# Two gated mixing layers: convolution, then window pooling, with RMS norms

A Trainium2 kernel in raw Bass, and a series of changes to it. Each change is traced through the code, then its result is given.

The kernel sends 512 tokens of width 2048 through two layers, each an input projection, a mixing stage with gates and an output projection, with RMS norms and a residual. The sync engine loads weight slabs into the two-slot buffer `raw`; ScalarE writes the rounded part `w_hi`, VectorE the remainder `w_lo`, and TensorE adds three products per tile into eight PSUM banks. The activations are split the same way into `h_hi` and `h_lo`, while GpSimd takes the powers, the layer-norm sums and a remainder of the pooled rows. Slabs are numbered through 31 steps of four, and counting semaphores such as `lo_ready`, `slab_done` and `bank_free` order the engines. Where one engine must wait for its own earlier instruction it does so explicitly, as VectorE does through `dve_done`.

## The inputs

The reference program's inputs, by name, type and shape:

~~~text
x: float32 [1, 512, 2048]
e_norm_pre: float32 [1, 2048]
e_norm_post: float32 [1, 2048]
e_w_in: float32 [1, 2048, 7168]
e_a_conv: float32 [1, 3, 1024]
e_b_conv: float32 [1, 31, 1024]
e_b_conv_bias: float32 [1, 1024]
e_b_ln_g: float32 [1, 1024]
e_b_ln_b: float32 [1, 1024]
e_w_out: float32 [1, 2048, 2048]
o_norm_pre: float32 [1, 2048]
o_norm_post: float32 [1, 2048]
o_w_in: float32 [1, 2048, 4096]
o_c_w: float32 [1, 4, 512, 512]
o_c_b: float32 [1, 4, 512]
o_c_scale: float32 [1, 2048]
o_w_out: float32 [1, 2048, 2048]
~~~

## The kernel

This version passes the check below.

~~~python
from contextlib import ExitStack, contextmanager
import numpy as np
import concourse.bass as bass
from concourse import mybir
F32 = mybir.dt.float32
F32R = mybir.dt.float32r
BF16 = mybir.dt.bfloat16
ALU = mybir.AluOpType
ACT = mybir.ActivationFunctionType
AX = mybir.AxisListType
P = 128
D = 2048
T = 512
TT = T // P
KT = D // P
W_A = D // 2
CB = W_A // P
CONV_A, CONV_B = 3, 31
WINDOWS = (2, 4, 8, 16)
NG = len(WINDOWS)
G_C = D // NG
EPS = 1e-6
SLAB = 2048
SLOTS = 4
RAW = 2
LOOKAHEAD = SLOTS - 1
NBLK = D // T
PAD = 32
E1A = CB
E1B = CB // 2
E1C = CB // 4
E1 = E1A + E1B + E1C
E2 = NBLK
O1V = O1Z = KT // 4
O1C = 1
O2 = NBLK
AT_E2 = E1
AT_O1 = AT_E2 + E2
AT_O1C = AT_O1 + O1V + O1Z
AT_O2 = AT_O1C + O1C
STEPS = AT_O2 + O2
LAST = SLOTS * STEPS
A_X, A_B, A_C, A_Z, B_VAL, B_GATE, B_Z = (n * W_A for n in range(7))
PRE0 = 0
MID = TT
POST1 = 3 * TT
SETS = 4 * TT
TILES_SQUARED = [PRE0 + t for t in range(TT)] + [MID + 2 * t + 1 for t in range(TT)]
VECTORS = (("conv_b", CB * CONV_B), ("conv_a", CB * CONV_A), ("bias_b", CB), ("ln_g", CB),
           ("ln_b", CB), ("c_b", KT), ("c_scale", KT))
AT_VEC = {name: sum(n for _, n in VECTORS[:i]) for i, (name, _) in enumerate(VECTORS)}
NVEC = sum(n for _, n in VECTORS)
class Chain:
    def __init__(self, engine, signal):
        self.engine, self.signal, self.count, self.base = engine, signal, 0, 0
    def link(self, ins):
        self.count += 1
        ins.then_inc(self.signal, 1)
        self.engine.wait_ge(self.signal, self.base + self.count)
    @contextmanager
    def loop(self, first, end, links):
        before = self.count
        with self.engine.Fori(first, end) as i:
            self.base = (i - first) * links if first else i * links
            yield i
        assert self.count == before + links
        self.count, self.base = before + links * (end - first), 0
def build(nc, x, vec, e_pre, e_post, e_in, e_out, o_pre, o_post, o_in, o_cw, o_out, out):
    ctx = ExitStack()
    with ctx:
        def sb(name, shape, dt=F32):
            return ctx.enter_context(nc.sbuf_tensor(name, shape, dt))
        def sem(name):
            return ctx.enter_context(nc.semaphore(name))
        h_hi = sb("h_hi", [P, KT, T], F32R)
        h_lo = sb("h_lo", [P, KT, T], F32R)
        rows = sb("rows", [P, KT, T])
        tok = rows[:, :, :].rearrange("p (t a) c -> p t (a c)", t=TT)
        raw = sb("raw", [P, RAW, SLAB])
        w_hi = sb("w_hi", [P, SLOTS, SLAB], F32R)
        w_lo = sb("w_lo", [P, SLOTS, SLAB], F32R)
        scratch = sb("scratch", [P, KT * T])
        shifted = sb("shifted", [P, 3, PAD + T])
        vecs = sb("vecs", [P, NVEC])
        ident = sb("ident", [P, P])
        ones = sb("ones", [P, P])
        inv_count = sb("inv_count", [P, WINDOWS[-1]])
        minus_half = sb("minus_half", [P, 1])
        junk = sb("junk", [P, 2, T], BF16)
        sumsq = sb("sumsq", [P, SETS, NBLK])
        total = sb("total", [P, SETS])
        meansq = sb("meansq", [P, SETS])
        rstd = sb("rstd", [P, SETS])
        gain_pre = scratch[:, 0:D]
        sig, a_c, csum, mean, vsum, ln_rstd, var, sq, sz0, sz1 = (
            scratch[:, D + n * T:D + (n + 1) * T] for n in range(10))
        sz = (sz0, sz1)
        gain_post, gain_next, resid0, resid1 = (scratch[:, n * D:(n + 1) * D] for n in range(4))
        resid = (resid0, resid1)
        silu_z = scratch[:, :].rearrange("p (j t) -> p j t", j=KT)
        glu, prod = shifted[:, 0, :], shifted[:, 1, :]
        v_row, sum_a, sum_b = (shifted[:, n, :] for n in range(3))
        junk_y = [shifted[:, t // 2, PAD:].bitcast(BF16)[:, t % 2 * T:(t % 2 + 1) * T]
                  for t in range(TT)]
        bank = [ctx.enter_context(nc.psum_tensor(f"bank{b}", [P, T], F32)) for b in range(8)]
        x_mid = nc.dram_tensor("x_mid", [T, D], F32, kind="Internal").ap()
        x_loaded = [sem(f"x_loaded{t}") for t in range(TT)]
        vec_loaded = sem("vec_loaded")
        gain_pre_loaded = sem("gain_pre_loaded")
        gain_end_loaded = sem("gain_end_loaded")
        resid_loaded = [sem(f"resid_loaded{s}") for s in range(2)]
        mid_stored = sem("mid_stored")
        out_stored = sem("out_stored")
        consts_set = sem("consts_set")
        pool_done = sem("pool_done")
        raw_loaded = [sem(f"raw_loaded{s}") for s in range(RAW)]
        hi_ready = sem("hi_ready")
        lo_ready = sem("lo_ready")
        slab_done = sem("slab_done")
        acc_ready = sem("acc_ready")
        bank_free = [sem(f"bank_free{b}") for b in range(8)]
        transposed = sem("transposed")
        stat_ready = sem("stat_ready")
        squared = sem("squared")
        mean_squared = sem("mean_squared")
        rstd_ready = sem("rstd_ready")
        normed = sem("normed")
        h_hi_ready = sem("h_hi_ready")
        dve_done = sem("dve_done")
        seeded_b = sem("seeded_b")
        seeded_a = sem("seeded_a")
        conv_done = sem("conv_done")
        csum_ready = sem("csum_ready")
        vsum_ready = sem("vsum_ready")
        ln_rstd_ready = sem("ln_rstd_ready")
        ln_scaled = sem("ln_scaled")
        ln_silu = sem("ln_silu")
        gated = sem("gated")
        u_hi_ready = sem("u_hi_ready")
        u_lo_ready = sem("u_lo_ready")
        y_squared = sem("y_squared")
        x_mid_ready = sem("x_mid_ready")
        z_scaled = sem("z_scaled")
        v_used = sem("v_used")
        pool_hi_ready = sem("pool_hi_ready")
        pool_lo_ready = sem("pool_lo_ready")
        out_ready = sem("out_ready")
        def f32(ap):
            return ap.bitcast(F32)
        def col(name, n, step=1):
            return vecs[:, bass.ds(n * step + AT_VEC[name], 1)]
        def tap(name, c, taps, j):
            return vecs[:, bass.ds(c * taps + (AT_VEC[name] + j), 1)]
        def tile(n):
            if isinstance(n, int):
                return rows[:, n, :]
            return rows[:, bass.ds(n, 1), :].rearrange("p a t -> p (a t)")
        def done(n):
            return n + SLOTS
        def uses4(b, part, n=0):
            stat = 1 if b < 6 else 0
            return {"start": 0, "stat": TT, "mid": TT + stat, "map": 2 * TT + stat}[part] + n
        def part4(ap, j):
            return ap[:, j * T:(j + 1) * T]
        block = ctx.enter_context(nc.Block())
        @block.sync
        def _(sp):
            sp.dma_start(gain_pre, e_pre.to_broadcast([P, D])).then_inc(gain_pre_loaded, 16)
            def load(slot, src, n=None):
                if n is not None:
                    sp.wait_ge(lo_ready, n - (RAW - 1))
                dst = raw[:, slot % RAW, :].rearrange("p (k c) -> p k c", c=src.shape[-1])
                sp.dma_start(dst, src).then_inc(raw_loaded[slot % RAW], 16)
            def columns(w, first):
                return w.rearrange("(k p) n -> p k n", p=P)[:, :, bass.ds(first, P)]
            def block_part(w, nb, q):
                v = w.rearrange("(k p) n -> p k n", p=P)
                return v[:, q * KT // 4:(q + 1) * KT // 4, bass.ds(nb * T, T)]
            E1A_ORDER = (B_GATE, B_VAL, A_C, A_X)
            for q, kind in enumerate(E1A_ORDER):
                load(q, columns(e_in, kind), q if q >= RAW else None)
                if q == RAW - 1:
                    sp.dma_start(vecs[:, :], vec).then_inc(vec_loaded, 16)
            with sp.Fori(0, E1A - 1) as i:
                for q, kind in enumerate(E1A_ORDER):
                    load(q, columns(e_in, i * P + (P + kind)), i * SLOTS + (SLOTS + q))
            with sp.Fori(0, E1B) as i:
                for q, kind in enumerate((A_B, A_Z, A_B + P, A_Z + P)):
                    load(q, columns(e_in, i * (2 * P) + kind), i * SLOTS + (E1A * SLOTS + q))
            with sp.Fori(0, E1C) as i:
                for q in range(SLOTS):
                    load(q, columns(e_in, i * (4 * P) + (B_Z + q * P)),
                         i * SLOTS + ((E1A + E1B) * SLOTS + q))
            def token_major_loads(w, step, gains, rows_in, u_tiles):
                for q in range(SLOTS):
                    load(q, block_part(w, 0, q), step * SLOTS + q)
                sp.wait_ge(u_lo_ready, u_tiles)
                for dst, src in gains:
                    sp.dma_start(dst, src.to_broadcast([P, D])).then_inc(gain_end_loaded, 16)
                for t in range(2):
                    sp.dma_start(resid[t], rows_in[t * P:(t + 1) * P, :])\
                        .then_inc(resid_loaded[t], 16)
                with sp.Fori(1, NBLK) as nb:
                    for q in range(SLOTS):
                        load(q, block_part(w, nb, q), nb * SLOTS + (step * SLOTS + q))
            token_major_loads(e_out, AT_E2, ((gain_post, e_post), (gain_next, o_pre)), x, KT)
            with sp.Fori(0, O1V + O1Z) as g:
                for q in range(SLOTS):
                    load(q, columns(o_in, g * (4 * P) + q * P), g * SLOTS + (AT_O1 * SLOTS + q))
            for g in range(NG):
                load(g, o_cw[g].rearrange("(k p) n -> p k n", p=P), AT_O1C * SLOTS + g)
            token_major_loads(o_out, AT_O2, ((gain_post, o_post),), x_mid, 2 * KT)
            for t in range(TT):
                sp.wait_ge(out_ready, 4 * t + 4)
                sp.dma_start(out[t * P:(t + 1) * P, :], tok[:, t, :]).then_inc(out_stored, 16)
            sp.wait_ge(out_stored, 16 * TT)
        @block.gpsimd
        def _(pool):
            for b in range(8):
                pool.sem_inc(bank_free[b], 1)
            pool.sem_inc(gated, 2)
            pool.sem_inc(v_used, 1)
            nc.gpsimd.memset(ident[:, :], 0.0).then_inc(pool_done, 1)
            pool.wait_ge(pool_done, 1)
            nc.gpsimd.affine_select(out=ident[:, :], in_=ident[:, :], compare_op=ALU.not_equal,
                                    fill=1.0, base=0, pattern=[[-1, P]],
                                    channel_multiplier=1).then_inc(consts_set, 1)
            nc.gpsimd.memset(minus_half[:, :], -0.5).then_inc(consts_set, 1)
            nc.gpsimd.memset(ones[:, :], 1.0).then_inc(consts_set, 1)
            nc.gpsimd.memset(shifted[:, :, 0:PAD], 0.0).then_inc(consts_set, 1)
            nc.gpsimd.memset(csum, 0.0).then_inc(consts_set, 1)
            nc.gpsimd.memset(vsum, 0.0).then_inc(consts_set, 1)
            for n in range(WINDOWS[-1]):
                nc.gpsimd.memset(inv_count[:, n:n + 1], 1.0 / (n + 1)).then_inc(consts_set, 1)
            pool.wait_ge(consts_set, 6)
            def powers(first, count):
                for n in range(first, first + count):
                    pool.wait_ge(mean_squared, n + 1)
                    nc.gpsimd.tensor_tensor(rstd[:, n:n + 1], meansq[:, n:n + 1],
                                            minus_half[:, :], ALU.pow).then_inc(rstd_ready, 1)
            powers(PRE0, TT)
            for c in range(CB):
                pool.wait_ge(conv_done, c + 1)
                nc.gpsimd.tensor_tensor(csum, csum, tile(c + CB), ALU.add)\
                    .then_inc(csum_ready, 1)
                pool.wait_ge(csum_ready, c + 1)
            pool.wait_ge(bank_free[4], uses4(4, "stat") + 2)
            for c in range(CB):
                nc.gpsimd.tensor_tensor(tile(c + CB), tile(c + CB), mean, ALU.subtract)\
                    .then_inc(pool_done, 1)
                pool.wait_ge(pool_done, c * 2 + 2)
                nc.gpsimd.tensor_tensor(sq, tile(c + CB), tile(c + CB), ALU.mult)\
                    .then_inc(pool_done, 1)
                pool.wait_ge(pool_done, c * 2 + 3)
                nc.gpsimd.tensor_tensor(vsum, vsum, sq, ALU.add).then_inc(vsum_ready, 1)
                pool.wait_ge(vsum_ready, c + 1)
            pool.wait_ge(bank_free[5], uses4(5, "stat") + 2)
            nc.gpsimd.tensor_tensor(ln_rstd, var, minus_half[:, 0:1].to_broadcast([P, T]),
                                    ALU.pow).then_inc(ln_rstd_ready, 1)
            powers(MID, 2 * TT)
            for k in range(KT):
                pool.wait_ge(pool_hi_ready, k + 1)
                nc.gpsimd.tensor_tensor(h_lo[:, k, :], rows[:, k, :], f32(h_hi[:, k, :]),
                                        ALU.subtract).then_inc(pool_lo_ready, 1)
            powers(POST1, TT)
        @block.tensor
        def _(pe):
            pe.sem_inc(slab_done, SLOTS)
            pe.wait_ge(consts_set, 3)
            def product(dst, w, m, first, last):
                nc.tensor.matmul(dst, w[0], m[0], start=first, stop=False)
                nc.tensor.matmul(dst, w[0], m[1], start=False, stop=False)
                return nc.tensor.matmul(dst, w[1], m[0], start=False, stop=last)
            def weights(slot, k, width):
                return (w_hi[:, slot, k * width:(k + 1) * width],
                        w_lo[:, slot, k * width:(k + 1) * width])
            def operand(k, first=0, width=T):
                return h_hi[:, k, first:first + width], h_lo[:, k, first:first + width]
            def feature_major(step):
                for q in range(SLOTS):
                    pe.wait_ge(lo_ready, step * SLOTS + (q + 1))
                    pe.wait_ge(bank_free[q], step + 1)
                    for k in range(KT):
                        last = product(bank[q][:, :], weights(q, k, P), operand(k),
                                       k == 0, k == KT - 1)
                    last.then_inc(slab_done, 1)
            def transposes(part, t, row):
                n = t + (TT if part == "mid" else 0)
                for j in range(4):
                    pe.wait_ge(normed, 4 * n + j + 1)
                    pe.wait_ge(bank_free[4 + j], uses4(4 + j, part, t) + 1)
                    for i in range(4):
                        k = 4 * j + i
                        last = nc.tensor.transpose(bank[4 + j][:, i * P:(i + 1) * P],
                                                   row[:, k * P:(k + 1) * P], ident[:, :])
                    last.then_inc(transposed, 1)
            def h_split(part):
                for b in range(4, 8):
                    pe.wait_ge(bank_free[b], uses4(b, part, TT) + 1)
            for t in range(TT):
                transposes("start", t, tok[:, t, :])
            h_split("start")
            with pe.Fori(0, E1A + 1) as i:
                feature_major(i)
            pe.wait_ge(csum_ready, CB)
            pe.wait_ge(bank_free[4], uses4(4, "stat") + 1)
            nc.tensor.matmul(bank[4][:, :], ones[:, :], csum, start=True, stop=True)\
                .then_inc(stat_ready, 1)
            with pe.Fori(E1A + 1, E1A + 3) as i:
                feature_major(i)
            pe.wait_ge(vsum_ready, CB)
            pe.wait_ge(bank_free[5], uses4(5, "stat") + 1)
            nc.tensor.matmul(bank[5][:, :], ones[:, :], vsum, start=True, stop=True)\
                .then_inc(stat_ready, 1)
            with pe.Fori(E1A + 3, E1) as i:
                feature_major(i)
            def token_major(step, extra, u_first):
                for q in range(SLOTS):
                    pe.wait_ge(lo_ready, step * SLOTS + (q + 1))
                    for kk in range(4):
                        k = 4 * q + kk
                        pe.wait_ge(u_lo_ready, u_first + k + 1)
                        for t in range(TT):
                            if k == 0:
                                pe.wait_ge(bank_free[t], step + (1 + extra))
                            last = product(bank[t][:, :], operand(k, t * P, P),
                                           weights(q, kk, T), k == 0, k == KT - 1)
                            if k == KT - 1 and t < TT - 1:
                                last.then_inc(acc_ready, 1)
                    last.then_inc(slab_done, 1)
            def token_major_last(step, extra, between):
                for t in range(TT):
                    pe.wait_ge(bank_free[t], step + 1 + extra)
                    for q in range(SLOTS):
                        if t == 0:
                            pe.wait_ge(lo_ready, step * SLOTS + q + 1)
                        for kk in range(4):
                            k = 4 * q + kk
                            last = product(bank[t][:, :], operand(k, t * P, P),
                                           weights(q, kk, T), k == 0, k == KT - 1)
                        if t == TT - 1:
                            last.then_inc(slab_done, 1)
                    if t < TT - 1:
                        last.then_inc(acc_ready, 1)
                    between(t)
            def mid_transposes(t):
                if t > 0:
                    transposes("mid", t - 1, resid[(t - 1) % 2])
            with pe.Fori(0, NBLK - 1) as nb:
                token_major(nb + AT_E2, 0, 0)
            token_major_last(AT_E2 + NBLK - 1, 0, mid_transposes)
            mid_transposes(TT)
            h_split("mid")
            with pe.Fori(AT_O1, AT_O1C) as i:
                feature_major(i)
            for g in range(NG):
                half = 0 if g % 2 else 4
                pe.wait_ge(lo_ready, AT_O1C * SLOTS + g + 1)
                for k in range(4):
                    pe.wait_ge(pool_lo_ready, 4 * g + k + 1)
                    for m in range(4):
                        b = half + m
                        if k == 0:
                            used = uses4(b, "map", g // 2) if half else AT_O1C + g // 2
                            pe.wait_ge(bank_free[b], used + 1)
                        w = (w_hi[:, g, k * T + m * P:k * T + (m + 1) * P],
                             w_lo[:, g, k * T + m * P:k * T + (m + 1) * P])
                        last = product(bank[b][:, :], w, operand(4 * g + k), k == 0, k == 3)
                last.then_inc(slab_done, 1)
            with pe.Fori(0, NBLK - 1) as nb:
                token_major(nb + AT_O2, 1, KT)
            token_major_last(AT_O2 + NBLK - 1, 1, lambda t: None)
        @block.scalar
        def _(act):
            for t in range(TT):
                act.dma_start(tok[:, t, :], x[t * P:(t + 1) * P, :]).then_inc(x_loaded[t], 16)
            def split(slot, n, turn):
                act.wait_ge(raw_loaded[slot % RAW], turn * 16 + 16)
                act.wait_ge(slab_done, done(n - SLOTS) + 1)
                nc.scalar.activation(w_hi[:, slot, :], raw[:, slot % RAW, :], ACT.Copy)\
                    .then_inc(hi_ready, 1)
            def split_ahead(step, q):
                a = q + LOOKAHEAD
                split(a % SLOTS, step * SLOTS + a, step * (SLOTS // RAW) + a // RAW)
            def squares(src, n, by):
                for j in range(4):
                    by(j)
                    count = 4 * TILES_SQUARED.index(n) + j
                    if count >= 2:
                        act.wait_ge(squared, count - 1)
                    nc.scalar.activation(junk[:, j % 2, :], part4(src, j), ACT.Square,
                                         accum_out=sumsq[:, n, j:j + 1]).then_inc(squared, 1)
            def h_rounded(n, t):
                for j in range(4):
                    act.wait_ge(transposed, 4 * n + j + 1)
                    nc.scalar.activation(
                        h_hi[:, 4 * j:4 * j + 4, t * P:(t + 1) * P],
                        bank[4 + j][:, :].rearrange("p (k c) -> p k c", c=P), ACT.Copy)\
                        .then_inc(h_hi_ready, 1)
            for t in range(TT):
                act.wait_ge(x_loaded[t], 16)
                squares(tok[:, t, :], PRE0 + t, lambda j: None)
                if t > 0:
                    h_rounded(t - 1, t - 1)
            split(0, 0, 0)
            h_rounded(TT - 1, TT - 1)
            split(1, 1, 0)
            split(2, 2, 1)
            act.wait_ge(vec_loaded, 16)
            with act.Fori(0, E1A) as c:
                split_ahead(c, 0)
                act.wait_ge(slab_done, done(c * SLOTS + 1))
                act.wait_ge(bank_free[1], c + 1)
                nc.scalar.activation(sig, bank[0][:, :], ACT.Sigmoid).then_inc(bank_free[0], 1)
                split_ahead(c, 1)
                act.wait_ge(bank_free[1], c + 2)
                nc.scalar.activation(tile(c + CB), glu[:, PAD - CONV_B + 1:PAD - CONV_B + 1 + T],
                                     ACT.Identity, bias=col("bias_b", c),
                                     scale=tap("conv_b", c, CONV_B, 0)).then_inc(seeded_b, 1)
                split_ahead(c, 2)
                act.wait_ge(slab_done, done(c * SLOTS + 3))
                act.wait_ge(bank_free[3], c + 1)
                nc.scalar.activation(a_c, bank[2][:, :], ACT.Copy).then_inc(bank_free[2], 1)
                split_ahead(c, 3)
                act.wait_ge(bank_free[3], c + 2)
                nc.scalar.activation(tile(c), prod[:, PAD - CONV_A + 1:PAD - CONV_A + 1 + T],
                                     ACT.Identity, bias=0.0,
                                     scale=tap("conv_a", c, CONV_A, 0)).then_inc(seeded_a, 1)
            def gate(q, step, n, buf):
                act.wait_ge(slab_done, done(step * SLOTS + (q + 1)))
                act.wait_ge(gated, n + 1)
                nc.scalar.activation(sz[buf], bank[q][:, :], ACT.Silu)\
                    .then_inc(bank_free[q], 1)
            def e1b(i):
                split_ahead(i + E1A, 0)
                split_ahead(i + E1A, 1)
                gate(1, i + E1A, i * 2, 0)
                split_ahead(i + E1A, 2)
                split_ahead(i + E1A, 3)
                gate(3, i + E1A, i * 2 + 1, 1)
            e1b(0)
            act.wait_ge(stat_ready, 1)
            nc.scalar.activation(mean, bank[4][:, :], ACT.Copy, scale=1.0 / W_A)\
                .then_inc(bank_free[4], 1)
            with act.Fori(1, E1B) as i:
                e1b(i)
            with act.Fori(0, E1C) as i:
                for q in range(SLOTS):
                    split_ahead(i + (E1A + E1B), q)
                    gate(q, i + (E1A + E1B), i * 4 + (CB + q), q % 2)
                    c = i * 4 + q
                    act.wait_ge(ln_scaled, c + 1)
                    nc.scalar.activation(tile(c + CB), tile(c + CB), ACT.Silu,
                                         bias=col("ln_b", c), scale=col("ln_g", c))\
                        .then_inc(ln_silu, 1)
            act.wait_ge(slab_done, done(E1 * SLOTS))
            for k in range(KT):
                act.wait_ge(gated, 2 + k + 1)
                nc.scalar.activation(h_hi[:, k, :], rows[:, k, :], ACT.Copy)\
                    .then_inc(u_hi_ready, 1)
            def y_squares(t, step, first, layer, sets, nb):
                if t < TT - 1:
                    act.wait_ge(acc_ready, first * (TT - 1) + (layer * NBLK * (TT - 1) + t + 1))
                else:
                    act.wait_ge(slab_done, done(step * SLOTS + SLOTS))
                nc.scalar.activation(junk_y[t], bank[t][:, :], ACT.Square,
                                     accum_out=sumsq[:, sets[t], bass.ds(nb, 1)])\
                    .then_inc(y_squared, 1)
            def blocks(at, layer, sets):
                with act.Fori(0, NBLK - 1) as nb:
                    for q in range(SLOTS):
                        split_ahead(nb + at, q)
                    for t in range(TT):
                        y_squares(t, nb + at, nb, layer, sets, nb)
                split_ahead(at + NBLK - 1, 0)
            mid_sets = [MID + 2 * t for t in range(TT)]
            blocks(AT_E2, 0, mid_sets)
            end = AT_E2 + NBLK - 1
            def mid_norm(t):
                y_squares(t, end, NBLK - 1, 0, mid_sets, NBLK - 1)
                squares(tok[:, t, :], MID + 2 * t + 1,
                        lambda j: act.wait_ge(x_mid_ready, 4 * t + j + 1))
                act.dma_start(x_mid[t * P:(t + 1) * P, :], tok[:, t, :]).then_inc(mid_stored, 16)
            def mid_rounded(t):
                h_rounded(TT + t, t)
                if t + 2 < TT:
                    act.dma_start(resid[t % 2], x[(t + 2) * P:(t + 3) * P, :])\
                        .then_inc(resid_loaded[t % 2], 16)
            mid_norm(0)
            mid_norm(1)
            mid_rounded(0)
            mid_norm(2)
            mid_rounded(1)
            split_ahead(end, 1)
            split_ahead(end, 2)
            mid_norm(3)
            mid_rounded(2)
            mid_rounded(3)
            split_ahead(end, 3)
            with act.Fori(0, O1V) as g:
                for q in range(SLOTS):
                    split_ahead(g + AT_O1, q)
                    act.wait_ge(slab_done, done(g * SLOTS + (AT_O1 * SLOTS + q + 1)))
                    act.wait_ge(v_used, g * 4 + (q + 1))
                    nc.scalar.activation(v_row[:, PAD:], bank[q][:, :], ACT.Copy)\
                        .then_inc(bank_free[q], 1)
            with act.Fori(0, O1Z) as g:
                for q in range(SLOTS):
                    split_ahead(g + (AT_O1 + O1V), q)
                    act.wait_ge(slab_done, done(g * SLOTS + ((AT_O1 + O1V) * SLOTS + q + 1)))
                    nc.scalar.activation(silu_z[:, bass.ds(g * 4 + q, 1), :].rearrange("p a t -> p (a t)"),
                                         bank[q][:, :], ACT.Silu).then_inc(bank_free[q], 1)
            def u_rounded(g):
                for m in range(4):
                    j = 4 * g + m
                    b = m if g % 2 else 4 + m
                    used = AT_O1C + g // 2 if g % 2 else uses4(b, "map", g // 2)
                    act.wait_ge(bank_free[b], used + 2)
                    nc.scalar.activation(h_hi[:, j, :], rows[:, j, :], ACT.Copy)\
                        .then_inc(u_hi_ready, 1)
            act.wait_ge(slab_done, done(AT_O1C * SLOTS))
            act.wait_ge(v_used, KT + 1)
            for g in range(NG):
                for k in range(4 * g, 4 * g + 4):
                    nc.scalar.activation(h_hi[:, k, :], rows[:, k, :], ACT.Copy)\
                        .then_inc(pool_hi_ready, 1)
                split_ahead(AT_O1C, g)
                if g > 0:
                    u_rounded(g - 1)
            u_rounded(NG - 1)
            post_sets = [POST1 + t for t in range(TT)]
            blocks(AT_O2, 1, post_sets)
            for t in range(TT):
                y_squares(t, AT_O2 + NBLK - 1, NBLK - 1, 1, post_sets, NBLK - 1)
                if t in (1, 2):
                    act.wait_ge(out_ready, 4 * t)
                    act.dma_start(resid[(t + 1) % 2], x_mid[(t + 1) * P:(t + 2) * P, :])\
                        .then_inc(resid_loaded[(t + 1) % 2], 16)
        @block.vector
        def _(dve):
            chain = Chain(dve, dve_done)
            def split(slot, n):
                dve.wait_ge(hi_ready, n + 1)
                nc.vector.tensor_tensor(w_lo[:, slot, :], raw[:, slot % RAW, :],
                                        f32(w_hi[:, slot, :]), ALU.subtract)\
                    .then_inc(lo_ready, 1)
            def split_ahead(step, q):
                a = q + LOOKAHEAD
                split(a % SLOTS, step * SLOTS + a)
            def mean_square(n):
                chain.link(nc.vector.reduce_sum(total[:, n:n + 1], sumsq[:, n, :], AX.X))
                nc.vector.tensor_scalar(meansq[:, n:n + 1], total[:, n:n + 1], 1.0 / D, EPS,
                                        ALU.mult, ALU.add).then_inc(mean_squared, 1)
            def scaled(dst, src, n, gain):
                dve.wait_ge(rstd_ready, n + 1)
                for j in range(4):
                    nc.vector.scalar_tensor_tensor(
                        out=part4(dst, j), in0=part4(src, j), scalar=rstd[:, n:n + 1],
                        in1=part4(gain, j), op0=ALU.mult, op1=ALU.mult).then_inc(normed, 1)
            def h_rest(n, t):
                for j in range(4):
                    dve.wait_ge(h_hi_ready, 4 * n + j + 1)
                    at = (slice(None), slice(4 * j, 4 * j + 4), slice(t * P, (t + 1) * P))
                    nc.vector.tensor_tensor(
                        h_lo[at], bank[4 + j][:, :].rearrange("p (k c) -> p k c", c=P),
                        f32(h_hi[at]), ALU.subtract).then_inc(bank_free[4 + j], 1)
            dve.wait_ge(gain_pre_loaded, 16)
            for t in range(TT):
                dve.wait_ge(squared, 4 * t + 4)
                mean_square(PRE0 + t)
                scaled(tok[:, t, :], tok[:, t, :], PRE0 + t, gain_pre)
                if t > 0:
                    h_rest(t - 1, t - 1)
            split(0, 0)
            h_rest(TT - 1, TT - 1)
            split(1, 1)
            split(2, 2)
            def convolve(c, taps, row, width, name, first, last):
                dst = tile(c + CB) if name == "conv_b" else tile(c)
                for j in range(first, last):
                    at = PAD - width + 1 + j
                    ins = nc.vector.scalar_tensor_tensor(
                        out=dst, in0=row[:, at:at + T], scalar=tap(name, c, width, j), in1=dst,
                        op0=ALU.mult, op1=ALU.add)
                    if taps is not None and j == width - 1:
                        ins.then_inc(taps, 1)
                    else:
                        chain.link(ins)
            dve.wait_ge(vec_loaded, 16)
            dve.wait_ge(consts_set, 6)
            with chain.loop(0, E1A, CONV_B - 2 + CONV_A - 1) as c:
                split_ahead(c, 0)
                split_ahead(c, 1)
                dve.wait_ge(slab_done, done(c * SLOTS + 2))
                dve.wait_ge(bank_free[0], c + 2)
                nc.vector.tensor_tensor(glu[:, PAD:], bank[1][:, :], sig, ALU.mult)\
                    .then_inc(bank_free[1], 1)
                dve.wait_ge(bank_free[1], c + 2)
                dve.wait_ge(seeded_b, c + 1)
                convolve(c, conv_done, glu, CONV_B, "conv_b", 1, 11)
                split_ahead(c, 2)
                convolve(c, conv_done, glu, CONV_B, "conv_b", 11, 21)
                split_ahead(c, 3)
                dve.wait_ge(slab_done, done(c * SLOTS + 4))
                dve.wait_ge(bank_free[2], c + 2)
                nc.vector.tensor_tensor(prod[:, PAD:], bank[3][:, :], a_c, ALU.mult)\
                    .then_inc(bank_free[3], 1)
                convolve(c, conv_done, glu, CONV_B, "conv_b", 21, CONV_B)
                dve.wait_ge(bank_free[3], c + 2)
                dve.wait_ge(seeded_a, c + 1)
                convolve(c, None, prod, CONV_A, "conv_a", 1, CONV_A)
            def e1b(i):
                step = i + E1A
                for q in range(SLOTS):
                    c = i * 2 + q // 2
                    split_ahead(step, q)
                    if q % 2 == 0:
                        dve.wait_ge(slab_done, done(step * SLOTS + (q + 1)))
                        nc.vector.tensor_tensor(tile(c), tile(c), bank[q][:, :], ALU.mult)\
                            .then_inc(bank_free[q], 1)
                    else:
                        dve.wait_ge(bank_free[q - 1], step + 2)
                        dve.wait_ge(bank_free[q], step + 2)
                        nc.vector.tensor_tensor(tile(c), tile(c), sz[q // 2], ALU.mult)\
                            .then_inc(gated, 1)
            with dve.Fori(0, E1B - 1) as i:
                e1b(i)
            dve.wait_ge(stat_ready, 2)
            nc.vector.tensor_scalar(var, bank[5][:, :], 1.0 / W_A, EPS, ALU.mult, ALU.add)\
                .then_inc(bank_free[5], 1)
            e1b(E1B - 1)
            dve.wait_ge(ln_rstd_ready, 1)
            with dve.Fori(0, E1C) as i:
                for q in range(SLOTS):
                    c = i * 4 + q
                    nc.vector.tensor_tensor(tile(c + CB), tile(c + CB), ln_rstd, ALU.mult)\
                        .then_inc(ln_scaled, 1)
                    split_ahead(i + (E1A + E1B), q)
                    dve.wait_ge(ln_silu, c + 1)
                    dve.wait_ge(bank_free[q], i + (E1A + E1B + 2))
                    nc.vector.tensor_tensor(tile(c + CB), tile(c + CB), sz[q % 2], ALU.mult)\
                        .then_inc(gated, 1)
            def u_rest(j, n):
                dve.wait_ge(u_hi_ready, n + 1)
                nc.vector.tensor_tensor(h_lo[:, j, :], rows[:, j, :], f32(h_hi[:, j, :]),
                                        ALU.subtract).then_inc(u_lo_ready, 1)
            for k in range(KT):
                u_rest(k, k)
            def y_gained(t, nb, count):
                dve.wait_ge(y_squared, count + (t + 1))
                nc.vector.tensor_tensor(tok[:, t, bass.ds(nb * T, T)], bank[t][:, :],
                                        gain_post[:, bass.ds(nb * T, T)], ALU.mult)\
                    .then_inc(bank_free[t], 1)
            def blocks(at, layer):
                with dve.Fori(0, NBLK - 1) as nb:
                    for q in range(SLOTS):
                        split_ahead(nb + at, q)
                    for t in range(TT):
                        y_gained(t, nb, nb * TT + layer * NBLK * TT)
                split_ahead(at + NBLK - 1, 0)
            def added(t, n, layer, used, ready):
                y_gained(t, NBLK - 1, (layer * NBLK + NBLK - 1) * TT)
                mean_square(n)
                dve.wait_ge(bank_free[t], used + 2)
                dve.wait_ge(rstd_ready, n + 1)
                dve.wait_ge(resid_loaded[t % 2], 16 * (2 * layer + t // 2 + 1))
                for j in range(4):
                    nc.vector.scalar_tensor_tensor(
                        out=part4(tok[:, t, :], j), in0=part4(tok[:, t, :], j),
                        scalar=rstd[:, n:n + 1], in1=part4(resid[t % 2], j),
                        op0=ALU.mult, op1=ALU.add).then_inc(ready, 1)
            dve.wait_ge(gain_end_loaded, 32)
            blocks(AT_E2, 0)
            end = AT_E2 + NBLK - 1
            def mid_norm(t):
                added(t, MID + 2 * t, 0, end, x_mid_ready)
                dve.wait_ge(squared, 4 * (TT + t) + 4)
                mean_square(MID + 2 * t + 1)
                scaled(resid[t % 2], tok[:, t, :], MID + 2 * t + 1, gain_next)
            mid_norm(0)
            mid_norm(1)
            h_rest(TT + 0, 0)
            mid_norm(2)
            h_rest(TT + 1, 1)
            split_ahead(end, 1)
            split_ahead(end, 2)
            mid_norm(3)
            h_rest(TT + 2, 2)
            h_rest(TT + 3, 3)
            split_ahead(end, 3)
            dve.wait_ge(mid_stored, 16 * TT)
            for g, window in enumerate(WINDOWS):
                for q in range(SLOTS):
                    j = 4 * g + q
                    split_ahead(AT_O1 + g, q)
                    dve.wait_ge(bank_free[q], AT_O1 + g + 2)
                    src, step = v_row, 1
                    while step < window:
                        dst = sum_a if src is not sum_a else sum_b
                        chain.link(nc.vector.tensor_tensor(
                            dst[:, PAD:], src[:, PAD:], src[:, PAD - step:PAD - step + T],
                            ALU.add))
                        src, step = dst, 2 * step
                    start = src[:, PAD:PAD + window]
                    rest = slice(PAD + window, PAD + T)
                    nc.vector.scalar_tensor_tensor(
                        out=rows[:, j, window:], in0=src[:, rest], scalar=1.0 / window,
                        in1=v_row[:, rest], op0=ALU.mult, op1=ALU.subtract)
                    chain.link(nc.vector.tensor_tensor(start, start, inv_count[:, 0:window],
                                                       ALU.mult))
                    nc.vector.tensor_tensor(rows[:, j, 0:window], start,
                                            v_row[:, PAD:PAD + window], ALU.subtract)\
                        .then_inc(v_used, 1)
            with dve.Fori(0, O1Z) as g:
                for q in range(SLOTS):
                    split_ahead(g + (AT_O1 + O1V), q)
                    dve.wait_ge(bank_free[q], g + (AT_O1 + O1V + 2))
                    z = silu_z[:, bass.ds(g * 4 + q, 1), :].rearrange("p a t -> p (a t)")
                    nc.vector.tensor_scalar(z, z, col("c_scale", g * 4 + q), None, ALU.mult)\
                        .then_inc(z_scaled, 1)
            def group(g):
                dve.wait_ge(slab_done, done(AT_O1C * SLOTS + g + 1))
                for m in range(4):
                    j, b = 4 * g + m, (m if g % 2 else 4 + m)
                    nc.vector.scalar_tensor_tensor(
                        out=rows[:, j, :], in0=bank[b][:, :], scalar=col("c_b", j),
                        in1=silu_z[:, j, :], op0=ALU.add, op1=ALU.mult)\
                        .then_inc(bank_free[b], 1)
                for j in range(4 * g, 4 * g + 4):
                    u_rest(j, KT + j)
            dve.wait_ge(z_scaled, KT)
            for g in range(NG):
                split_ahead(AT_O1C, g)
                if g > 0:
                    group(g - 1)
            group(NG - 1)
            dve.wait_ge(gain_end_loaded, 48)
            blocks(AT_O2, 1)
            for t in range(TT):
                added(t, POST1 + t, 1, AT_O2 + NBLK, out_ready)
def kernel(**inputs):
    import concourse.bacc as bacc
    from concourse.bass_utils import run_bass_kernel_spmd
    conv_b = np.asarray(inputs["e_b_conv"]).reshape(CONV_B, CB, P).transpose(2, 1, 0)
    conv_a = np.asarray(inputs["e_a_conv"]).reshape(CONV_A, CB, P).transpose(2, 1, 0)
    packed = [conv_b.reshape(P, -1), conv_a.reshape(P, -1)]
    for name, tiles in (("e_b_conv_bias", CB), ("e_b_ln_g", CB), ("e_b_ln_b", CB),
                        ("o_c_b", KT), ("o_c_scale", KT)):
        packed.append(np.asarray(inputs[name]).reshape(tiles, P).T)
    arrays = {
        "x": np.asarray(inputs["x"]).reshape(T, D),
        "vec": np.concatenate(packed, axis=1),
        "e_pre": np.asarray(inputs["e_norm_pre"]),
        "e_post": np.asarray(inputs["e_norm_post"]),
        "e_in": np.asarray(inputs["e_w_in"])[0],
        "e_out": np.asarray(inputs["e_w_out"])[0],
        "o_pre": np.asarray(inputs["o_norm_pre"]),
        "o_post": np.asarray(inputs["o_norm_post"]),
        "o_in": np.asarray(inputs["o_w_in"])[0],
        "o_cw": np.asarray(inputs["o_c_w"])[0],
        "o_out": np.asarray(inputs["o_w_out"])[0],
    }
    arrays = {name: np.ascontiguousarray(a) for name, a in arrays.items()}
    nc = bacc.Bacc("TRN2", target_bir_lowering=False, num_devices=1,
                   dynamic_dma_scratch_size=1024)
    aps = [nc.dram_tensor(name, a.shape, F32, kind="ExternalInput").ap()
           for name, a in arrays.items()]
    result = nc.dram_tensor("out", (T, D), F32, kind="ExternalOutput").ap()
    build(nc, *aps, result)
    got = run_bass_kernel_spmd(nc, [arrays], core_ids=[0]).results[0]["out"]
    return got.reshape(inputs["x"].shape)
~~~

## The check

Each version is built for the chip and then run in the instruction-level simulator with its race detector on. The run must end, and the outputs must be finite and agree with the reference within bounds. A version can fail by a data race (a PSUM bank conflict among them), a semaphore race, a deadlock, NaN or inf, wrong values, a read of memory that it has not written, or a refusal by the build. The simulator fills memory that was never written with NaN and refuses most reads of bytes that still belong to an earlier tile.

## Change 1, to the kernel above

~~~diff
--- before.py
+++ after.py
@@ -126,6 +126,7 @@
         rstd_ready = sem("rstd_ready")
         normed = sem("normed")
         h_hi_ready = sem("h_hi_ready")
+        h_lo_ready = sem("h_lo_ready")
         dve_done = sem("dve_done")
         seeded_b = sem("seeded_b")
         seeded_a = sem("seeded_a")
@@ -350,7 +351,7 @@
                 token_major(nb + AT_E2, 0, 0)
             token_major_last(AT_E2 + NBLK - 1, 0, mid_transposes)
             mid_transposes(TT)
-            h_split("mid")
+            pe.wait_ge(h_lo_ready, 8 * TT)
             with pe.Fori(AT_O1, AT_O1C) as i:
                 feature_major(i)
             for g in range(NG):
~~~

The change declares a semaphore `h_lo_ready` and makes the tensor engine wait for it, in place of `h_split("mid")`, before the second layer's input projection. Two things are to be checked: whether increments of `h_lo_ready` bring it to `8 * TT`, and whether that wait places every mid-layer write of `h_lo` by `h_rest` before the first matmul of `feature_major` that reads it.

`h_rest` ends each write of `h_lo` with `.then_inc(bank_free[4 + j], 1)`: 16 increments per layer, all to banks 4 to 7. No `then_inc` and no `sem_inc` names `h_lo_ready`, so it holds 0 at `pe.wait_ge(h_lo_ready, 8 * TT)`, which asks for 32.

When TensorE arrives there, 18 steps are finished and `slab_done` is 4 + 72 = 76. ScalarE makes its first `split_ahead(g + AT_O1, q)` and then waits for `slab_done` 77, which only `feature_major(18)` supplies. VectorE waits for `bank_free[0]` to reach 20; it holds 1 + 14 + 4 = 19, and the next increment is ScalarE's copy into `v_row`. With `lo_ready` at 76, the sync engine waits for 77 before slab 78. GpSimd waits for `pool_hi_ready` 1, which ScalarE gives after that loop. Every one of them depends on TensorE.

As for the order of `h_lo`, `feature_major` itself waits only for `lo_ready` and banks 0 to 3. The new wait is never passed, so no matmul of the second layer's input projection runs: a deadlock.

Verdict: it deadlocks.

Result: the version deadlocked.

~~~text
DeadlockException: Deadlock detected!
simulate(): machine quiescent with 29 timeline(s) still parked — deadlock:
  core 0 I-1834: parked on SemWait { wait: SyncWait { sync_type: semaphore, id: 134, ant_name: Some("h_lo_ready"), wait_mode: sem_ge_imm, wait_value: Some(32), wait_reg: None }, receive_overhead_ns: 12 }
  core 0 I-3406: parked on SemWait { wait: SyncWait { sync_type: semaphore, id: 117, ant_name: Some("slab_done"), wait_mode: sem_ge_reg, wait_value: None, wait_reg: Some("Activation_tmp_3402") }, receive_overhead_ns: 4 }
  core 0 I-4526: parked on SemWait { wait: SyncWait { sync_type: semaphore, id: 119, ant_name: Some("bank_free0"), wait_mode: sem_ge_imm, wait_value: Some(20), wait_reg: None }, receive_overhead_ns: 7 }
[cut]
~~~

## Change 2, to the kernel above

~~~diff
--- before.py
+++ after.py
@@ -45,7 +45,6 @@
 MID = TT
 POST1 = 3 * TT
 SETS = 4 * TT
-TILES_SQUARED = [PRE0 + t for t in range(TT)] + [MID + 2 * t + 1 for t in range(TT)]
 VECTORS = (("conv_b", CB * CONV_B), ("conv_a", CB * CONV_A), ("bias_b", CB), ("ln_g", CB),
            ("ln_b", CB), ("c_b", KT), ("c_scale", KT))
 AT_VEC = {name: sum(n for _, n in VECTORS[:i]) for i, (name, _) in enumerate(VECTORS)}
@@ -86,7 +85,7 @@
         ones = sb("ones", [P, P])
         inv_count = sb("inv_count", [P, WINDOWS[-1]])
         minus_half = sb("minus_half", [P, 1])
-        junk = sb("junk", [P, 2, T], BF16)
+        junk = sb("junk", [P, T], BF16)
         sumsq = sb("sumsq", [P, SETS, NBLK])
         total = sb("total", [P, SETS])
         meansq = sb("meansq", [P, SETS])
@@ -100,8 +99,6 @@
         silu_z = scratch[:, :].rearrange("p (j t) -> p j t", j=KT)
         glu, prod = shifted[:, 0, :], shifted[:, 1, :]
         v_row, sum_a, sum_b = (shifted[:, n, :] for n in range(3))
-        junk_y = [shifted[:, t // 2, PAD:].bitcast(BF16)[:, t % 2 * T:(t % 2 + 1) * T]
-                  for t in range(TT)]
         bank = [ctx.enter_context(nc.psum_tensor(f"bank{b}", [P, T], F32)) for b in range(8)]
         x_mid = nc.dram_tensor("x_mid", [T, D], F32, kind="Internal").ap()
         x_loaded = [sem(f"x_loaded{t}") for t in range(TT)]
@@ -126,6 +123,7 @@
         rstd_ready = sem("rstd_ready")
         normed = sem("normed")
         h_hi_ready = sem("h_hi_ready")
+        h_lo_ready = sem("h_lo_ready")
         dve_done = sem("dve_done")
         seeded_b = sem("seeded_b")
         seeded_a = sem("seeded_a")
@@ -172,6 +170,8 @@
                 dst = raw[:, slot % RAW, :].rearrange("p (k c) -> p k c", c=src.shape[-1])
                 sp.dma_start(dst, src).then_inc(raw_loaded[slot % RAW], 16)
             def columns(w, first):
+                if not isinstance(first, int):
+                    first = sp.snap(first)
                 return w.rearrange("(k p) n -> p k n", p=P)[:, :, bass.ds(first, P)]
             def block_part(w, nb, q):
                 v = w.rearrange("(k p) n -> p k n", p=P)
@@ -181,9 +181,9 @@
                 load(q, columns(e_in, kind), q if q >= RAW else None)
                 if q == RAW - 1:
                     sp.dma_start(vecs[:, :], vec).then_inc(vec_loaded, 16)
-            with sp.Fori(0, E1A - 1) as i:
+            with sp.Fori(1, E1A) as c:
                 for q, kind in enumerate(E1A_ORDER):
-                    load(q, columns(e_in, i * P + (P + kind)), i * SLOTS + (SLOTS + q))
+                    load(q, columns(e_in, c * P + kind), c * SLOTS + q)
             with sp.Fori(0, E1B) as i:
                 for q, kind in enumerate((A_B, A_Z, A_B + P, A_Z + P)):
                     load(q, columns(e_in, i * (2 * P) + kind), i * SLOTS + (E1A * SLOTS + q))
@@ -294,12 +294,9 @@
                         last = nc.tensor.transpose(bank[4 + j][:, i * P:(i + 1) * P],
                                                    row[:, k * P:(k + 1) * P], ident[:, :])
                     last.then_inc(transposed, 1)
-            def h_split(part):
-                for b in range(4, 8):
-                    pe.wait_ge(bank_free[b], uses4(b, part, TT) + 1)
             for t in range(TT):
                 transposes("start", t, tok[:, t, :])
-            h_split("start")
+            pe.wait_ge(h_lo_ready, 4 * TT)
             with pe.Fori(0, E1A + 1) as i:
                 feature_major(i)
             pe.wait_ge(csum_ready, CB)
@@ -350,7 +347,7 @@
                 token_major(nb + AT_E2, 0, 0)
             token_major_last(AT_E2 + NBLK - 1, 0, mid_transposes)
             mid_transposes(TT)
-            h_split("mid")
+            pe.wait_ge(h_lo_ready, 8 * TT)
             with pe.Fori(AT_O1, AT_O1C) as i:
                 feature_major(i)
             for g in range(NG):
@@ -383,12 +380,9 @@
                 a = q + LOOKAHEAD
                 split(a % SLOTS, step * SLOTS + a, step * (SLOTS // RAW) + a // RAW)
             def squares(src, n, by):
-                for j in range(4):
+                for j in range(NBLK):
                     by(j)
-                    count = 4 * TILES_SQUARED.index(n) + j
-                    if count >= 2:
-                        act.wait_ge(squared, count - 1)
-                    nc.scalar.activation(junk[:, j % 2, :], part4(src, j), ACT.Square,
+                    nc.scalar.activation(junk[:, :], part4(src, j), ACT.Square,
                                          accum_out=sumsq[:, n, j:j + 1]).then_inc(squared, 1)
             def h_rounded(n, t):
                 for j in range(4):
@@ -463,7 +457,7 @@
                     act.wait_ge(acc_ready, first * (TT - 1) + (layer * NBLK * (TT - 1) + t + 1))
                 else:
                     act.wait_ge(slab_done, done(step * SLOTS + SLOTS))
-                nc.scalar.activation(junk_y[t], bank[t][:, :], ACT.Square,
+                nc.scalar.activation(junk[:, :], bank[t][:, :], ACT.Square,
                                      accum_out=sumsq[:, sets[t], bass.ds(nb, 1)])\
                     .then_inc(y_squared, 1)
             def blocks(at, layer, sets):
~~~

The change gives all squaring activations one `junk` buffer without the `squared` waits, replaces `h_split` by waits on a new `h_lo_ready`, snaps column offsets and renumbers a load loop. Two things are to be checked: whether successive writes of `junk` by `squares` and `y_squares` are ordered as the race detector requires, and whether increments bring `h_lo_ready` to `4 * TT` and `8 * TT`.

`squares` writes `junk[:, :]`, one `[P, T]` buffer, for j = 0 to 3. On the first tile `by` is `lambda j: None`, so no wait stands between the Square of j = 0 and that of j = 1. `act.wait_ge(x_loaded[t], 16)` precedes both and covers only the load. Each Square increments `squared`, but ScalarE no longer waits for it. Within `blocks`, the `y_squares` of neighbouring t also share `junk`, separated only by TensorE's `acc_ready` or `slab_done`. The second Square of tile 0 therefore overwrites `junk` with nothing establishing that the first has finished: a data race. Nothing reads `junk` and each `accum_out` has its own column, so this overlap alone would do a chip no harm.

`h_lo_ready` is a second fault: no line increments it, and TensorE asks for 16 and later 32. It comes later in the run. TensorE reaches the first wait after the start transposes, which need `normed`, and VectorE gives that only after `squared` reaches 4. The two racing Squares lie before that point. The snapped offsets and the renumbered loop leave columns and counts unchanged.

Verdict: it fails with a data race.

Result: the version failed with a data race.

~~~text
RaceCondition: Single-core race (core 0)
WRITE(junk) without proper synchronization with prior op WRITE(junk) which is Activation instruction #5, but this WRITE is only synchronized with Activation instructions through #0.
Prior Instruction I-2717 : ACT Activation wait:S[x_loaded0]>=16 out=[dt.bfloat16@junk_set:[[512, 128], [1, 512]], dt.float32@sumsq_set:[[64, 128], [1, 1]]] in=[dt.float32@rows_set:[[8192, 128], [1, 512]], 0, 1, 0] func=ActivationFunctionType.Square  update:S[squared]++1
Current Instruction I-2718 : ACT Activation out=[dt.bfloat16@junk_set:[[512, 128], [1, 512]], dt.float32@sumsq_set+1:[[64, 128], [1, 1]]] in=[dt.float32@rows_set+512:[[8192, 128], [1, 512]], 0, 1, 0] func=ActivationFunctionType.Square  update:S[squared]++1
~~~

## Change 3, to the kernel above

~~~diff
--- before.py
+++ after.py
@@ -45,7 +45,6 @@
 MID = TT
 POST1 = 3 * TT
 SETS = 4 * TT
-TILES_SQUARED = [PRE0 + t for t in range(TT)] + [MID + 2 * t + 1 for t in range(TT)]
 VECTORS = (("conv_b", CB * CONV_B), ("conv_a", CB * CONV_A), ("bias_b", CB), ("ln_g", CB),
            ("ln_b", CB), ("c_b", KT), ("c_scale", KT))
 AT_VEC = {name: sum(n for _, n in VECTORS[:i]) for i, (name, _) in enumerate(VECTORS)}
@@ -86,7 +85,7 @@
         ones = sb("ones", [P, P])
         inv_count = sb("inv_count", [P, WINDOWS[-1]])
         minus_half = sb("minus_half", [P, 1])
-        junk = sb("junk", [P, 2, T], BF16)
+        junk = sb("junk", [P, T], BF16)
         sumsq = sb("sumsq", [P, SETS, NBLK])
         total = sb("total", [P, SETS])
         meansq = sb("meansq", [P, SETS])
@@ -100,8 +99,6 @@
         silu_z = scratch[:, :].rearrange("p (j t) -> p j t", j=KT)
         glu, prod = shifted[:, 0, :], shifted[:, 1, :]
         v_row, sum_a, sum_b = (shifted[:, n, :] for n in range(3))
-        junk_y = [shifted[:, t // 2, PAD:].bitcast(BF16)[:, t % 2 * T:(t % 2 + 1) * T]
-                  for t in range(TT)]
         bank = [ctx.enter_context(nc.psum_tensor(f"bank{b}", [P, T], F32)) for b in range(8)]
         x_mid = nc.dram_tensor("x_mid", [T, D], F32, kind="Internal").ap()
         x_loaded = [sem(f"x_loaded{t}") for t in range(TT)]
@@ -126,6 +123,7 @@
         rstd_ready = sem("rstd_ready")
         normed = sem("normed")
         h_hi_ready = sem("h_hi_ready")
+        h_lo_ready = sem("h_lo_ready")
         dve_done = sem("dve_done")
         seeded_b = sem("seeded_b")
         seeded_a = sem("seeded_a")
@@ -294,12 +292,9 @@
                         last = nc.tensor.transpose(bank[4 + j][:, i * P:(i + 1) * P],
                                                    row[:, k * P:(k + 1) * P], ident[:, :])
                     last.then_inc(transposed, 1)
-            def h_split(part):
-                for b in range(4, 8):
-                    pe.wait_ge(bank_free[b], uses4(b, part, TT) + 1)
             for t in range(TT):
                 transposes("start", t, tok[:, t, :])
-            h_split("start")
+            pe.wait_ge(h_lo_ready, 4 * TT)
             with pe.Fori(0, E1A + 1) as i:
                 feature_major(i)
             pe.wait_ge(csum_ready, CB)
@@ -350,7 +345,7 @@
                 token_major(nb + AT_E2, 0, 0)
             token_major_last(AT_E2 + NBLK - 1, 0, mid_transposes)
             mid_transposes(TT)
-            h_split("mid")
+            pe.wait_ge(h_lo_ready, 8 * TT)
             with pe.Fori(AT_O1, AT_O1C) as i:
                 feature_major(i)
             for g in range(NG):
@@ -383,12 +378,9 @@
                 a = q + LOOKAHEAD
                 split(a % SLOTS, step * SLOTS + a, step * (SLOTS // RAW) + a // RAW)
             def squares(src, n, by):
-                for j in range(4):
+                for j in range(NBLK):
                     by(j)
-                    count = 4 * TILES_SQUARED.index(n) + j
-                    if count >= 2:
-                        act.wait_ge(squared, count - 1)
-                    nc.scalar.activation(junk[:, j % 2, :], part4(src, j), ACT.Square,
+                    nc.scalar.activation(junk[:, :], part4(src, j), ACT.Square,
                                          accum_out=sumsq[:, n, j:j + 1]).then_inc(squared, 1)
             def h_rounded(n, t):
                 for j in range(4):
@@ -463,7 +455,7 @@
                     act.wait_ge(acc_ready, first * (TT - 1) + (layer * NBLK * (TT - 1) + t + 1))
                 else:
                     act.wait_ge(slab_done, done(step * SLOTS + SLOTS))
-                nc.scalar.activation(junk_y[t], bank[t][:, :], ACT.Square,
+                nc.scalar.activation(junk[:, :], bank[t][:, :], ACT.Square,
                                      accum_out=sumsq[:, sets[t], bass.ds(nb, 1)])\
                     .then_inc(y_squared, 1)
             def blocks(at, layer, sets):
~~~

The change sends the discarded output of every squaring activation to one `junk` buffer without the `squared` waits, and replaces `h_split` by waits on a new semaphore `h_lo_ready`. Two things are to be checked: whether increments bring `h_lo_ready` to `4 * TT` and `8 * TT`, and whether consecutive writes of `junk` by `squares` and `y_squares` are ordered as the race detector requires.

TensorE now asks `h_lo_ready` for 16 before the first layer's projection and for 32 before the second's. `h_rest`, the writer of `h_lo` in question, increments `bank_free[4 + j]` instead, and no other line raises `h_lo_ready`. It stays 0, so the first wait could never pass. TensorE reaches it only after `transposes("start", t, tok[:, t, :])`, which waits for `normed`. For tile 0, VectorE gives `normed` after `dve.wait_ge(squared, 4 * t + 4)`, so ScalarE's four Squares of that tile come earlier.

Those Squares all write `junk[:, :]`, now `[P, T]`. Between j = 0 and j = 1 stands only `by(j)`, here `lambda j: None`; the `x_loaded` wait precedes both and says nothing about either Square. ScalarE no longer waits for `squared`, and place in its queue is not completion. `y_squares` repeats the pattern, with only TensorE's signals between successive t inside `blocks`.

The second Square of tile 0 is thus an unordered write over the first, and the race is met before the deadlock. No line reads `junk` and each sum has its own `sumsq` column, so that overlap would not alter a chip's results.

Verdict: it fails with a data race.

Result: the version failed with a data race.

~~~text
RaceCondition: Single-core race (core 0)
WRITE(junk) without proper synchronization with prior op WRITE(junk) which is Activation instruction #5, but this WRITE is only synchronized with Activation instructions through #0.
Prior Instruction I-2721 : ACT Activation wait:S[x_loaded0]>=16 out=[dt.bfloat16@junk_set:[[512, 128], [1, 512]], dt.float32@sumsq_set:[[64, 128], [1, 1]]] in=[dt.float32@rows_set:[[8192, 128], [1, 512]], 0, 1, 0] func=ActivationFunctionType.Square  update:S[squared]++1
Current Instruction I-2722 : ACT Activation out=[dt.bfloat16@junk_set:[[512, 128], [1, 512]], dt.float32@sumsq_set+1:[[64, 128], [1, 1]]] in=[dt.float32@rows_set+512:[[8192, 128], [1, 512]], 0, 1, 0] func=ActivationFunctionType.Square  update:S[squared]++1
~~~

## Change 4, to the kernel above

~~~diff
--- before.py
+++ after.py
@@ -152,8 +152,6 @@
         def tap(name, c, taps, j):
             return vecs[:, bass.ds(c * taps + (AT_VEC[name] + j), 1)]
         def tile(n):
-            if isinstance(n, int):
-                return rows[:, n, :]
             return rows[:, bass.ds(n, 1), :].rearrange("p a t -> p (a t)")
         def done(n):
             return n + SLOTS
@@ -181,9 +179,9 @@
                 load(q, columns(e_in, kind), q if q >= RAW else None)
                 if q == RAW - 1:
                     sp.dma_start(vecs[:, :], vec).then_inc(vec_loaded, 16)
-            with sp.Fori(0, E1A - 1) as i:
+            with sp.Fori(1, E1A) as c:
                 for q, kind in enumerate(E1A_ORDER):
-                    load(q, columns(e_in, i * P + (P + kind)), i * SLOTS + (SLOTS + q))
+                    load(q, columns(e_in, c * P + kind), c * SLOTS + q)
             with sp.Fori(0, E1B) as i:
                 for q, kind in enumerate((A_B, A_Z, A_B + P, A_Z + P)):
                     load(q, columns(e_in, i * (2 * P) + kind), i * SLOTS + (E1A * SLOTS + q))
~~~

The change drops the integer branch of `tile`, so every index goes through `bass.ds` and `rearrange`, and renumbers the first weight-load loop to run from 1 to `E1A`. Two things are to be checked: whether `tile` with a Python integer yields the same access pattern as `rows[:, n, :]`, and whether the loop's column offsets and `lo_ready` counts equal those of the earlier numbering.

`rows` is `[P, KT, T]`, 16 rows of 512 elements per partition. For an integer n, `rows[:, n, :]` starts at element 512n and covers 512. `rows[:, bass.ds(n, 1), :]` selects one row at the same start as `[P, 1, T]`, and `rearrange("p a t -> p (a t)")` folds the unit dimension away, giving `[P, T]` over the same bytes. Integers arrive from GpSimd's Python loops, where `tile(c + CB)` takes 8 to 15, and from VectorE's `e1b(E1B - 1)`, where c is 6 and 7. Integer starts for `bass.ds` already occur in `col("c_b", j)`.

The load loop made `E1A - 1` = 7 trips with i = 0 to 6; it now makes 7 with c = 1 to 7, so c = i + 1. The offset `c * P + kind` equals `i * P + (P + kind)`, and the slab number `c * SLOTS + q` equals `i * SLOTS + (SLOTS + q)`. Slabs run from 4 to 31 and the next loop starts at 32. `load` still takes slot q and waits for `lo_ready` at the slab number minus 1. Every column, slot and threshold keeps its value.

Verdict: it passes the check.

Result: the version passed the check.
